# A change to a kernel

A Trainium2 kernel in raw Bass. Each change is traced through the code before it is run; then its result is given, and at the end why.

## The inputs

From the reference program:

~~~python
D_MODEL = 1024
BATCH = 1
SEQ = 256
DEPTH = 2
HEAD_DIM = 64
N_HEADS = D_MODEL // HEAD_DIM
D_MIX = N_HEADS * HEAD_DIM
H_A = N_HEADS // 2
H_B = N_HEADS - H_A
H_C = N_HEADS // 2
H_D = N_HEADS - H_C
D_FF = 256 * ((8 * D_MODEL + 3 * 256 - 1) // (3 * 256))
FFN_RES_WEIGHT = 0.5
Q_BLOCK = 128
MOBA_BLOCK = 256
MOBA_TOPK = 3
MOBA_Q_BLOCK = 64
DILATED_BRANCHES = ((128, 1), (512, 4), (2048, 16))
ROPE_THETA = 10000.0
RMS_EPS = 1e-6
N_EVEN = (DEPTH + 1) // 2
N_ODD = DEPTH // 2
DEPTH_2 = 1
NORM_EPS = 1e-6
PLE_DIM = 256
RW_HEADS = 8
RW_HEAD_DIM = 64
RW_WIDTH = RW_HEADS * RW_HEAD_DIM
RW_DECAY_LORA = 64
RW_ICLR_LORA = 64
RW_GATE_LORA = 128
RW_GN_EPS = 64e-5
RW_COLS = 3 * RW_WIDTH + 2 * RW_DECAY_LORA + 2 * RW_ICLR_LORA + RW_GATE_LORA
MLA_HEADS = 8
MLA_NOPE_DIM = 64
MLA_ROPE_DIM = 32
MLA_V_DIM = 64
MLA_QK_DIM = MLA_NOPE_DIM + MLA_ROPE_DIM
MLA_Q_RANK = 256
MLA_KV_RANK = 128
MLA_COLS = MLA_Q_RANK + MLA_KV_RANK + MLA_ROPE_DIM
N_BRANCHES = 2
def setup_inputs(seed=0):
    out = dict(first_inputs(seed))
    for name, value in second_inputs(seed + 1).items():
        if name != "x":
            out[name + "_2"] = value
    return out
def setup_inputs(seed=0):
    import zlib
    import numpy as np
    out = dict(_drawn_inputs(seed))
    spreads = {}
    factors = {'norm_ffn1': 2.891,
     'g_q_b': 7.936,
     'g_k_b': 8.0,
     'b_f': 3.716,
     'g_q_c': 6.557,
     'g_k_c': 6.888,
     'g_q_d': 8.0,
     'g_k_d': 8.0,
     'norm_ffn2': 3.442,
     'rw_w2_2': 64.0,
     'rw_a0_2': 3.967,
     'rw_k_k_2': 28.072,
     'rw_k_a_2': 8.646,
     'rw_gn_w_2': 26.584,
     'rw_gn_b_2': 64.0,
     'mla_g_qa_2': 8.0,
     'mla_g_kva_2': 5.497,
     'g_ple_2': 63.96,
     'rw_r_k_2': 5.367,
     'g_ffn_2': 8.0,
     'peer_u_2': 2.873}
    for name, (base, spread) in spreads.items():
        noise = np.random.default_rng([zlib.crc32(name.encode()), seed]).standard_normal(out[name].shape)
        drawn = base * np.exp(spread * noise) if base else spread * noise
        out[name] = __import__('jax').numpy.asarray(drawn.astype(out[name].dtype))
    for name, factor in factors.items():
        out[name] = (out[name] * factor).astype(out[name].dtype)
    return out
~~~

## The kernel

This version passes the check below. Parts that the changes do not touch are left out, as marked.

~~~python
from contextlib import ExitStack
import concourse.bass as bass
import numpy as np
from concourse import mybir
F32 = mybir.dt.float32
U32 = mybir.dt.uint32
F32R = mybir.dt.float32r
I32 = mybir.dt.int32
ACT = mybir.ActivationFunctionType
ALU = mybir.AluOpType
AX = mybir.AxisListType
P = 128
T = 256
D = 1024
KC = D // P
HD = 64
# ... lines 17 to 19 left out
EPS = 1e-6
N_KEYS = 128
NEG = -1.0e30
DECAY = float(np.exp(-0.5))
GN_EPS = 64e-5
# ... lines 25 to 32 left out
    VEC[_name] = _n
    _n += _w
NVEC = _n
CON = {}
_n = 0
# ... lines 38 to 44 stand in the diff
NCON = _n
NFIRST = CON["ident"]
def constants():
    c = np.zeros((P, NCON), np.float32)
    def put(name, value):
        value = np.asarray(value, np.float32)
        c[: value.shape[0], CON[name] : CON[name] + value.shape[1]] = value
    i = np.arange(P)
    row, col = i[:, None], i[None, :]
    put("ident", row == col)
    put("ones", np.ones((P, P)))
    put("heads", (row // HD) == (col // HD))
    put("suffix", -8.0 * (row >= col))
    put("after", -8.0 * np.ones((P, P)))
    tri = np.where(col <= row, 0.0, NEG)
    put("causal", np.concatenate([tri, np.zeros((P, P)), tri], 1))
    def branches(dist):
        n = ((dist >= 0) & (dist <= 128)).astype(int) + ((dist >= 0) & (dist % 4 == 0)) + ((dist >= 0) & (dist % 16 == 0))
        return np.where(n > 0, 8.0 * np.log(np.maximum(n, 1)), NEG)
    put("dilated", np.concatenate([branches(row - col), branches(128 + row - col), branches(row - col)], 1))
    inv = (1.0 / (np.float32(10000.0) ** (np.arange(0, HD, 2, dtype=np.float32) / np.float32(HD)))).astype(np.float32)
    ang = (np.arange(T, dtype=np.float32)[:, None] * inv[None, :]).astype(np.float32).astype(np.float64)
    put("cos", np.tile(np.cos(ang).T, (4, 1)))
    put("sin", np.tile(np.sin(ang).T, (4, 1)))
    turn = np.zeros((P, P))
    for h in (0, HD):
        for j in range(32):
            turn[h + 32 + j, h + j] = -1.0
            turn[h + j, h + 32 + j] = 1.0
    put("turn", turn)
    turn = np.zeros((P, 32))
    for j in range(16):
        turn[64 + 16 + j, j] = -1.0
# ... lines 78 to 90 stand in the diff
    put("inv", v)
    put("eps", np.tile(np.array([[EPS, GN_EPS, 1e-24, 0.0]]), (P, 1)))
    put("count", np.tile(np.arange(16)[None, :], (P, 1)))
    put("one", np.ones((P, 1)))
    return c
def pack_vectors(inputs):
    v = np.zeros((P, NVEC), np.float32)
    for name, at in VEC.items():
        a = np.asarray(inputs[name])
        if name.startswith("g_") and a.size == HD:
            v[:HD, at : at + 1] = a.reshape(HD, 1)
            v[HD:, at : at + 1] = a.reshape(HD, 1)
# ... lines 103 to 106 left out
def build(nc, A, out):
    ctx = ExitStack()
    with ctx:
        sb = lambda name, shape, dt=F32: ctx.enter_context(nc.sbuf_tensor(name + "_sb", shape, dt))
        sem = lambda name: ctx.enter_context(nc.semaphore(name))
# ... lines 112 to 118 left out
        con = sb("con", [P, NCON])
# ... lines 120 to 128 left out
        bank = [ctx.enter_context(nc.psum_tensor(f"bank{b}", [P, 512], F32)) for b in range(8)]
        def view(at, *shape, dt=None):
            n = int(np.prod(shape))
            assert at + n <= ARENA
            v = arena[:, at : at + n]
            if dt is not None:
                v = v.bitcast(dt)
            names = "abcde"[: len(shape)]
            if len(shape) == 1:
                return v
            return v.rearrange(f"p ({' '.join(names)}) -> p {' '.join(names)}", **{n_: s for n_, s in zip(names[1:], shape[1:])})
        C = lambda name, w, off=0: con[:, CON[name] + off : CON[name] + off + w]
        V = lambda name, c=0: vec[:, VEC[name] + c : VEC[name] + c + 1]
        ident = C("ident", P)
# ... lines 143 to 149 left out
        full = [sem(f"bank{b}_full") for b in range(8)]
# ... lines 151 to 153 left out
        def S(name):
            if name not in named:
                named[name] = sem(name)
            return named[name]
# ... lines 158 to 185 left out
        fill_of, fills = {}, [0] * 8
        def plan(label, b):
            fills[b] += 1
            assert label not in fill_of, label
            fill_of[label] = (b, fills[b])
        def fill_begin(pe, label):
            b, n = fill_of[label]
            if n > 1:
                pe.wait_ge(free[b], n - 1)
            return bank[b]
        def fill_end(ins, label):
            ins.then_inc(full[fill_of[label][0]], 1)
        def take(eng, label):
            b, n = fill_of[label]
            eng.wait_ge(full[b], n)
            return bank[b]
        def give(ins, label):
            ins.then_inc(free[fill_of[label][0]], 1)
        def filled(eng, label):
            b, n = fill_of[label]
            eng.wait_ge(full[b], n)
        def emptied(eng, label):
            b, n = fill_of[label]
            eng.wait_ge(free[b], n)
# ... lines 210 to 216 left out
        at = {}
# ... lines 218 to 335 left out
        VM = view(19744, 2, 8, HD + 1)
# ... lines 337 to 346 left out
        AR = view(9984, 8, 2, 2, P)
# ... lines 348 to 352 left out
        KD = view(24320, 8, T)
        KK = view(26368, 4, T)
        G2 = [sgate, hT]
        VTM = view(27392, 2, 512)
        BTM = sq[:, 0:4, :].rearrange("p a b -> p (a b)").rearrange("p (d n) -> p d n", d=2)
# ... lines 358 to 366 stand in the diff
        UU = [view(26880 + 128 * u, P) for u in range(4)]
        ST = view(1024, 8, P)
        LORA = [view(8960, 512), view(9472, 512), view(27648, 512)]
        MG = view(9984, 8, T)
        MT = view(12032, 8, T)
        WAVES = [(0, 0), (1, 1), (0, 1), (1, 0)]
        HTOK = view(0, 2, D)
        SC = [view(2048, 16, P), view(4096, 16, P)]
        QP = view(6144, 4, T)
        ACC = [view(6144, D), view(2048, D)]
# ... lines 377 to 391 left out
        RINV = view(10624, 16)
        EIDX = view(10640, 2, P, dt=U32)
        DOTS = view(10896, 2, P)
        WT = view(11152, 2, P)
        PEX = view(11408, 2, P)
# ... lines 397 to 403 stand in the diff
        UNITS = [(tb, h) for tb in range(2) for h in range(8)]
        FIRST_HEADS = 6
        PIN = view(25216, 2, T)
        KEYS = view(25728, 16, P)
# ... lines 408 to 452 left out
        for w in range(4):
            for u in range(4):
                for e in range(2):
                    plan(("gram", w, u, e), 4 * e + u)
            for l in range(7):
                for u in range(4):
                    plan(("W", w, l, u), u)
# ... lines 460 to 467 stand in the diff
                plan(("O", w, u), u)
            if w < 2:
                for u in range(4):
                    plan(("ST", w, u), 4 + u)
        for j in range(2):
# ... lines 473 to 505 left out
        def _(sp):
# ... lines 507 to 511 left out
            def ffn(f):
                gate, up, down = ffn_w[f]
                def part(kind, g, i=0):
                    k = at["ffn", f] + place(kind, g)
                    n0 = i * 512 + g * 256
                    if kind == "down":
                        fetch(k, slot(k, 2, D), down[bass.ds(n0, 256), :].rearrange("(k p) n -> p k n", p=P), i)
# ... lines 519 to 545 left out
            cols = [(256 * s, 256 * s + 256) for s in range(9)] + [(2304, 2336)]
# ... lines 547 to 569 left out
        def _(pe):
            owed = [0]
            owed_pairs = [0]
            def mm(dst, lhsT, rhs, start, stop_, loose=False):
                return pe.matmul(dst, lhsT, rhs, start=start, stop=stop_, skip_group_check=loose)
# ... lines 575 to 595 left out
            def ffn(f, n):
                base, base_s = CHUNKS * f, SPLIT0["ffn", f]
                def gate_up(c, i):
# ... lines 599 to 601 left out
                    for j, kind in enumerate(("gate", "up")):
# ... lines 603 to 605 left out
                        lo = wlo(kind, g).rearrange("p (k n) -> p k n", k=KC)
                        cols = slice(s * P, (s + 1) * P)
# ... lines 608 to 617 left out
                def down(c, i):
# ... lines 619 to 623 left out
                    lo = wlo("down", g).rearrange("p (k n) -> p k n", k=2)[:, c % 2, :]
                    for m in range(KC):
                        cols = slice(m * P, (m + 1) * P)
# ... lines 627 to 736 left out
            def stick_scores(p):
# ... lines 738 to 740 left out
                for e in range(2):
                    q, k = head(QK, 0, 2 * p + e), head(QK, 8, 2 * p + e)
                    mm(b[e][:, T : T + P], k[:, P:T], q[:, P:T], False, False, loose=True).then_inc(S("z_ready"), 1)
# ... lines 744 to 776 left out
            def layer(l):
# ... lines 778 to 780 left out
                for s in range(QKV_SLOTS):
# ... lines 782 to 784 left out
                    for half, label in enumerate(chunks_of(l, s)):
                        b = fill_begin(pe, label)
                        cols = slice(half * P, (half + 1) * P)
# ... lines 788 to 908 left out
            def recurrence():
# ... lines 910 to 912 left out
                for d in range(2):
                    for hp in range(4):
                        for j, name in enumerate(("lw", "la")):
# ... lines 916 to 923 left out
                for j in range(2):
                    b = fill_begin(pe, ("kkss", j))
                    pe.wait_ge(S("kksq_ready"), 1)
                    fill_end(mm(b[:, 0:512], C("heads", P), sq[:, 2 * j : 2 * j + 2, :].rearrange("p a b -> p (a b)"), True, True),
                             ("kkss", j))
                for j in range(4):
                    c, half = j // 2, j % 2
                    b = fill_begin(pe, ("vtm", j))
                    for i in range(2):
                        ins = pe.transpose(b[:, i * P : (i + 1) * P], US[:, 8 + 2 * half + i, c * P : (c + 1) * P], ident)
# ... lines 934 to 936 left out
                for j in range(8):
                    d = j // 4
                    b = fill_begin(pe, ("bkt", j))
                    pe.transpose(b[:, 0:P], BT[:, j, d, :], ident)
                    fill_end(pe.transpose(b[:, P : 2 * P], KT[:, j, d, :], ident), ("bkt", j))
                pe.wait_ge(S("bonus_in_ready"), 4)
                for j in range(2):
                    b = fill_begin(pe, ("bonus", j))
                    fill_end(mm(b[:, 0:512], C("heads", P), US[:, 4 + 2 * j : 6 + 2 * j, :].rearrange("p a b -> p (a b)"), True, True),
# ... lines 946 to 951 left out
                for w, (d, c) in enumerate(WAVES):
                    for u in range(4):
                        j = 4 * d + u
                        for e in range(2):
                            ps = slice(64 * e, 64 * e + 64)
                            b = fill_begin(pe, ("gram", w, u, e))
# ... lines 958 to 1001 stand in the diff
                        b = fill_begin(pe, ("O", w, u))
                        emptied(pe, ("U", w, u))
                        if w >= 2:
                            mm(b[:, 0:P], ST[:, j, :], AR[:, j, c, 1, :], True, False, loose=True)
                        for e in range(2):
                            o = b[64 * e : 64 * e + 64, 0:P]
                            mm(o, VTM[:, c, u * P + e * HD : u * P + (e + 1) * HD], M4[u][:, e, 3, :], w < 2, False, loose=w >= 2)
                            ins = mm(o, UU[u][:, e * HD : (e + 1) * HD], M4[u][:, e, 1, :], False, True, loose=w >= 2)
                        fill_end(ins, ("O", w, u))
                    if w < 2:
                        for u in range(4):
                            b = fill_begin(pe, ("ST", w, u))
                            for e in range(2):
                                ps = slice(64 * e, 64 * e + 64)
                                cols = slice(u * P + e * HD, u * P + (e + 1) * HD)
                                mm(b[ps, 0:HD], BTM[:, d, cols], UU[u][:, e * HD : (e + 1) * HD], True, False)
                                ins = mm(b[ps, 0:HD], KTM[:, d, cols], VTM[:, c, cols], False, True)
                            fill_end(ins, ("ST", w, u))
                for name in ("gmean", "gvar"):
                    for j in range(2):
# ... lines 1022 to 1028 left out
                        fill_end(mm(b[:, 0:512], C("heads", P), src[:, 2 * j : 2 * j + 2, :].rearrange("p a b -> p (a b)"), True, True),
# ... lines 1030 to 1159 left out
        def _(act):
            chain = Chain(act_done)
            act.dma_start(xT[:, :, :], rows(A["xT"])).then_inc(loaded_x, 16)
            act.dma_start(con[:, 0:NFIRST], A["con"][:, 0:NFIRST]).then_inc(loaded_c, 16)
# ... lines 1164 to 1167 left out
            def high(f, kind, g, i=0):
# ... lines 1169 to 1173 left out
                act.activation(whi(kind, g), ring[:, k % RING, :], ACT.Copy).then_inc(hi_ready, 1)
            def high_qkv(l, s):
# ... lines 1176 to 1179 left out
                act.activation(qhi(s), ring[:, k % RING, :], ACT.Copy).then_inc(hi_ready, 1)
            def norm(n):
# ... lines 1182 to 1197 left out
                if n <= 5:
                    for k in range(KC):
                        act.wait_ge(S("xraw_ready"), KC * n + k + 1)
                        act.activation(xh[:, k, :], sq[:, k, :], ACT.Copy).then_inc(xh_ready, 1)
            def ffn(f):
# ... lines 1203 to 1207 left out
                if f == 0:
                    act.dma_start(con[:, NFIRST:NCON], A["con"][:, NFIRST:NCON]).then_inc(S("masks_loaded"), 16)
                    act.dma_start(WF, rows(A["w_in_cd"][0])[:, :, 3 * D : 3 * D + 8]).then_inc(S("wf_loaded"), 16)
                    act.dma_start(small[0:8, 40:41], A["b_f"].rearrange("a n -> n a")).then_inc(S("bf_loaded"), 16)
                act.preload_act_table(ACT.Silu)
                def chunk(c, i=0):
# ... lines 1214 to 1216 left out
                    act.activation(HH[:, c % 2, :], hT[:, c % 2, :], ACT.Copy).then_inc(hh_ready, 1)
# ... lines 1218 to 1254 left out
            def stick_keep(p):
                zl = [ZL[2 * (p % 2) + e] for e in range(2)]
                for e in range(2):
                    act.wait_ge(S("z_ready"), 2 * p + e + 1)
                    act.activation(zl[e], bank[fill_of["z", 0, p, e][0]][:, 0:384], ACT.Abs).then_inc(S("abs_ready"), 1)
# ... lines 1260 to 1262 left out
                for e in range(2):
                    act.wait_ge(S("zexp_ready"), 2 * p + e + 1)
                    act.activation(zl[e], zl[e], ACT.Ln, bias=C("one", 1)).then_inc(S("ln_ready"), 1)
# ... lines 1266 to 1269 left out
            def layer(l):
# ... lines 1271 to 1300 left out
                if l == 1:
# ... lines 1302 to 1305 left out
                    act.activation(FG[0:8, 0, :], FG[0:8, 0, :], ACT.Ln, bias=C("one", 1)[0:8, :]).then_inc(S("fln_ready"), 1)
# ... lines 1307 to 1334 left out
            def gates(first, last):
                for m in range(first, last):
                    b = take(act, ("gate", m))
                    give(act.activation(GATES[:, m, :], b[:, 0:T], ACT.Copy), ("gate", m))
            def latent():
# ... lines 1340 to 1349 left out
                for h in range(8):
                    b = take(act, ("mq", h))
                    give(act.activation(QM[0:96, h, :], b[0:96, 0:T], ACT.Copy), ("mq", h))
                for h in range(8):
                    b = take(act, ("mk", h))
                    give(act.activation(KM[0:64, h, :], b[0:64, 0:T], ACT.Copy), ("mk", h))
# ... lines 1356 to 1358 left out
            def recurrence():
# ... lines 1360 to 1371 left out
                for hp in range(4):
                    b = take(act, ("lg", hp))
                    give(act.activation(G2[hp // 2][:, hp % 2, :], b[:, 0:T], ACT.Copy), ("lg", hp))
# ... lines 1375 to 1382 left out
                for d, (q, q_in, s) in enumerate(((CF, CE, 1.0), (CE, CF, -1.0))):
                    js = slice(4 * d, 4 * d + 4)
                    act.activation(BT[:, js, :, :], q[:, js, :, :], ACT.Exp, scale=-s).then_inc(S("expd_ready"), 1)
                    act.activation(AR[:, js, :, 0, :], q_in[:, js, :, :], ACT.Exp, scale=s).then_inc(S("expd_ready"), 1)
                    act.activation(AR[:, js, :, 1, :], q[:, js, :, :], ACT.Exp, scale=s).then_inc(S("expd_ready"), 1)
                act.activation(SSC, SSC, ACT.Exp).then_inc(S("carry_ready"), 1)
                gates(8, 16)
# ... lines 1390 to 1403 stand in the diff
                for j in range(2):
                    emptied(act, ("gmean", j))
                act.activation(sq[:, 0:4, :], YR, ACT.Square).then_inc(S("ysq_ready"), 1)
                for j in range(2):
                    b = take(act, ("gvar", j))
                    give(act.activation(sq[:, 4 + 2 * j : 6 + 2 * j, :].rearrange("p a b -> p (a b)"), b[:, 0:512], ACT.Sqrt,
                                        bias=eps(1), scale=1.0 / HD), ("gvar", j))
                for m in range(8):
                    b = take(act, ("br", 1, m))
                    give(act.activation(MT[:, m, :], b[:, 0:T], ACT.Copy), ("br", 1, m))
                act.dma_start(PIN, rows(A["pT"])).then_inc(S("p_loaded"), 16)
                act.dma_start(KEYS, A["sub_keys_t"].rearrange("h d k -> d h k")).then_inc(S("keys_loaded"), 16)
            def experts():
                def head_out(h):
                    for m in (2 * h, 2 * h + 1):
                        b = take(act, ("pq", m))
                        give(act.activation(QP[:, m % 4, :], b[:, 0:T], ACT.Copy), ("pq", m))
                    b = take(act, ("sc", h))
                    sc = b[:, 0:512].rearrange("p (t c k) -> p t c k", t=2, c=2)
                    act.activation(SC[0][:, 2 * h : 2 * h + 2, :], sc[:, 0, :, :], ACT.Copy)
                    give(act.activation(SC[1][:, 2 * h : 2 * h + 2, :], sc[:, 1, :, :], ACT.Copy), ("sc", h))
                for h in range(FIRST_HEADS):
                    head_out(h)
                    if h == 0:
                        for j in range(4):
                            b = take(act, ("htok", j))
                            give(act.activation(HTOK[:, j // 2, (j % 2) * 512 : (j % 2 + 1) * 512], b[:, 0:512], ACT.Copy), ("htok", j))
                for u, (tb, h) in enumerate(UNITS):
                    es = slice(16 * h, 16 * h + 16)
# ... lines 1433 to 1440 left out
                    for e in range(16):
# ... lines 1442 to 1444 left out
                        act.activation(DG[n % ND], ident, ACT.Copy, scale=WT[:, tb, 16 * h + e : 16 * h + e + 1]).then_inc(S("diag_ready"), 1)
                    if u == 0:
                        for m in range(FIRST_HEADS, 8):
                            head_out(m)
                        for m in range(8):
                            b = take(act, ("pp", m))
                            give(act.activation(PLE[:, m, :], b[:, 0:T], ACT.Copy), ("pp", m))
                    if h == 7:
                        act.wait_ge(S("v_used"), 128 * (tb + 1))
                        for half in range(2):
                            act.activation(ACC[tb][:, 512 * half : 512 * half + 512], bank[2 * tb + half][:, :],
                                           ACT.Copy).then_inc(S("sums_out"), 1)
# ... lines 1457 to 1478 left out
        def _(dve):
# ... lines 1480 to 1512 left out
            def ffn(f):
# ... lines 1514 to 1533 left out
                for m in range(4):
                    dve.wait_ge(y_ready, 4 * f + m + 1)
                    xs = xT[:, 2 * m : 2 * m + 2, :].rearrange("p a b -> p (a b)")
                    dve.scalar_tensor_tensor(out=xs, in0=bank[m][:, :], scalar=0.5, in1=xs, op0=ALU.mult,
                                             op1=ALU.add).then_inc(x_ready, 1)
# ... lines 1539 to 1543 left out
            def soft_max(l, i):
                for e in range(2):
# ... lines 1546 to 1554 left out
                    mask = C("dilated" if l == 1 and i < 4 else "causal", 384)
# ... lines 1556 to 1583 left out
            def stick_sum(p):
                for e in range(2):
# ... lines 1586 to 1588 left out
                    dve.tensor_tensor(ZL[j], ZL[j], ZR[j], ALU.add).then_inc(S("softplus_ready"), 1)
# ... lines 1590 to 1592 left out
            def layer(l):
# ... lines 1594 to 1604 left out
                def turn(i):
# ... lines 1606 to 1616 left out
                    dve.tensor_tensor(qk, qk, rot, ALU.add).then_inc(S("rope_ready"), 1)
                for s in range(QKV_SLOTS):
                    if s < 4:
                        for _, _, j in chunks_of(l, s):
# ... lines 1621 to 1623 left out
                            if j == 0:
                                dve.memset(VT[:, :, :, HD:], 1.0).then_inc(S("ones_ready"), 1)
# ... lines 1626 to 1656 left out
            def second_in():
# ... lines 1658 to 1660 left out
                for g in range(3):
# ... lines 1662 to 1667 left out
                    for m in range(5 * g, 5 * g + 5):
                        dve.scalar_tensor_tensor(out=US[:, m, :], in0=US[:, m, :], scalar=V("rw_mu_2", m),
                                                 in1=U0[:, m, 1 : T + 1], op0=ALU.mult, op1=ALU.add).then_inc(S("shifted"), 1)
            def latent():
# ... lines 1672 to 1674 left out
                link(dve.tensor_scalar(POSF[r, :], POSF[r, :], C("inv", 1)[r, :], None, ALU.mult))
                whole, hi, lo = 12582912.0, 6.28125, 0.0019353071795864769
# ... lines 1677 to 1693 left out
                for j in range(2):
                    b = take(dve, ("mv", j))
                    give(dve.tensor_copy(VM[:, j, :, 0:HD], b[:, 0:512].rearrange("p (a c) -> p a c", a=8)), ("mv", j))
                    if j == 0:
                        dve.memset(VM[:, :, :, HD:], 1.0).then_inc(S("ones_ready"), 1)
# ... lines 1699 to 1708 left out
                dve.tensor_tensor(QM[r, :, :], QM[r, :, :], TMPM[r, :, :], ALU.add).then_inc(S("mrope_ready"), 1)
# ... lines 1710 to 1714 left out
                dve.tensor_tensor(KM[r, :, :], KR[r, :].unsqueeze(1).broadcast_to([32, 8, T]),
                                  POSF[r, :].unsqueeze(1).broadcast_to([32, 8, T]), ALU.add).then_inc(S("mrope_ready"), 1)
                soft(2, 4)
            def recurrence():
# ... lines 1719 to 1723 left out
                for j in range(8):
                    for c in range(2):
                        ins = dve.tensor_tensor_scan(CF[:, j, c, :], C("ones", P), CE[:, j, c, :], 0.0, ALU.mult, ALU.add)
# ... lines 1727 to 1730 left out
                for buf in (CF, CE):
                    ins = dve.tensor_tensor(buf, buf, REF.unsqueeze(3).broadcast_to([P, 8, 2, P]), ALU.subtract)
                link(ins)
                dve.tensor_tensor(SSC, CF[:, :, 0, P - 1], REF[:, :, 1], ALU.add).then_inc(S("decay_ready"), 1)
# ... lines 1735 to 1748 left out
                for d in range(2):
                    js = slice(4 * d, 4 * d + 4)
# ... lines 1751 to 1753 left out
                    dve.tensor_tensor(AR[:, js, :, 0, :], AR[:, js, :, 0, :], kk4, ALU.mult)
                    dve.tensor_tensor(AR[:, js, :, 1, :], AR[:, js, :, 1, :], r4, ALU.mult).then_inc(S("ar_ready"), 1)
# ... lines 1756 to 1759 left out
                for j in range(4):
                    b = take(dve, ("vtm", j))
                    give(dve.tensor_copy(VTM[:, j // 2, (j % 2) * T : (j % 2 + 1) * T], b[:, 0:T]), ("vtm", j))
# ... lines 1763 to 1767 left out
                for j in range(2):
                    b = take(dve, ("bonus", j))
                    give(dve.tensor_tensor(flat(US[:, 2 * j : 2 * j + 2, :]), b[:, 0:512], flat(US[:, 8 + 2 * j : 10 + 2 * j, :]),
                                           ALU.mult), ("bonus", j))
                for j in range(2):
# ... lines 1773 to 1779 stand in the diff
                        for e in range(2):
                            b = take(dve, ("gram", w, u, e))
                            give(dve.tensor_tensor(M4[u][:, e, :, :].rearrange("p (k a) t -> p k a t", k=2),
                                                   b[:, 0:512].rearrange("p (k a t) -> p k a t", k=2, a=2), seen, ALU.mult),
                                 ("gram", w, u, e))
# ... lines 1785 to 1801 stand in the diff
                        if w < 2:
                            ins = dve.tensor_copy(y, b[:, 0:P])
                        else:
                            ins = dve.tensor_tensor(y, y, b[:, 0:P], ALU.add)
                        give(ins, ("O", w, u))
                    if w < 2:
                        for u in range(4):
                            j = 4 * d + u
                            b = take(dve, ("ST", w, u))
                            for e in range(2):
                                ps = slice(64 * e, 64 * e + 64)
                                ins = dve.tensor_scalar(ST[ps, j, ps], b[ps, 0:HD], SSC[ps, j : j + 1], None, ALU.mult)
                            give(ins, ("ST", w, u))
                for j in range(2):
# ... lines 1816 to 1819 left out
                    give(dve.scalar_tensor_tensor(out=ys, in0=b[:, 0:512], scalar=-1.0 / HD, in1=ys, op0=ALU.mult, op1=ALU.add),
# ... lines 1821 to 1825 left out
                for hp in range(4):
                    ins = dve.tensor_scalar(YR[:, hp, :], YR[:, hp, :], V("rw_gn_w_2", hp), V("rw_gn_b_2", hp), ALU.mult, ALU.add)
                link(ins)
                link(dve.tensor_tensor(YR, YR, US[:, 0:4, :], ALU.add))
# ... lines 1830 to 1833 left out
            def branches_out():
# ... lines 1835 to 1838 left out
                for m in range(8):
# ... lines 1840 to 1842 left out
                    dve.tensor_tensor(MG[:, m, :], MG[:, m, :], MT[:, m, :], ALU.add).then_inc(S("merged"), 1)
                residual(("y", 2))
            def top16(scores, scratch, vals, idx):
                n = len(scores)
                for r in range(2):
                    src = scratch if r else scores
                    lo = slice(8 * r, 8 * r + 8)
                    for j in range(n):
                        ins = dve.max(vals[j][:, lo], src[j])
# ... lines 1852 to 1861 left out
            def best_sums(tb, heads):
# ... lines 1863 to 1876 left out
                count = C("count", 16).unsqueeze(1).broadcast_to([P, 16, 16])
# ... lines 1878 to 1956 left out
        def _(pool):
# ... lines 1958 to 1985 left out
            for j in range(8):
                emptied(pool, ("la", j // 4, j % 4))
                link(pool.tensor_scalar(KD[:, j, :], RATE[:, j, :], 1.0, V("rw_k_a_2", j % 4), ALU.subtract, ALU.mult))
                link(pool.tensor_scalar(KD[:, j, :], KD[:, j, :], 1.0, None, ALU.add))
                pool.tensor_tensor(KD[:, j, :], KD[:, j, :], US[:, 4 + j % 4, :], ALU.mult).then_inc(S("kd_ready"), 1)
            pool.wait_ge(S("kd_ready"), 8)
            pool.wait_ge(S("kk_ready"), 4)
            link(pool.tensor_tensor(US[:, 4:8, :], KD[:, 0:4, :], KD[:, 4:8, :], ALU.add))
            for hp in range(4):
# ... lines 1995 to 2012 stand in the diff
                if n >= len(row):
                    pool.wait_ge(S(used), n - len(row) + 1)
                pool.indirect_dma_start(out=row[n % len(row)], out_offset=None, in_=A[table][0],
                                        in_offset=bass.IndirectOffsetOnAxis(ap=EIDX[:, tb, 16 * h + e : 16 * h + e + 1], axis=0))\
                    .then_inc(S(f"{loaded}{n % len(row)}_loaded"), 16)
# ... lines 2018 to 2025 left out
def kernel(**inputs):
# ... lines 2027 to 2029 left out
    take = lambda name: np.ascontiguousarray(np.asarray(inputs[name]))
    arrays["xT"] = np.ascontiguousarray(take("x")[0].T)
    arrays["pT"] = np.ascontiguousarray(take("p_2")[0, 0].T)
    arrays["positions"] = take("positions_2")[0]
    keys = take("peer_sub_keys_2")[0].reshape(16, N_KEYS, P)
    arrays["sub_keys_t"] = np.ascontiguousarray(keys.transpose(0, 2, 1))
    arrays["con"] = constants()
# ... lines 2037 to 2047 left out
    out = nc.dram_tensor("out", (D, T), F32, kind="ExternalOutput").ap()
    build(nc, aps, out)
    r = run_bass_kernel_spmd(nc, [arrays], core_ids=[0])
    return np.ascontiguousarray(r.results[0]["out"].T)[None]
~~~

## The check

Each version is built for the chip and then run in the instruction-level simulator with its race detector on. The run must end, and the outputs must be finite and agree with the reference within bounds. A version can fail by a data race, a semaphore race, a deadlock, NaN or inf, wrong values, a read of memory that it has not written, or a refusal by the build. The simulator fills memory that was never written with NaN and refuses most reads of bytes that still belong to an earlier tile.

## Change 1, to the kernel above

~~~diff
--- before.py
+++ after.py
@@ -38,7 +38,7 @@
 for _name, _w in (
     ("ones", 128), ("eps", 4), ("ident", 128), ("heads", 128), ("suffix", 128), ("after", 128), ("causal", 384),
     ("dilated", 384), ("cos", 256), ("sin", 256), ("turn", 128), ("turn_mla", 32), ("seen", 512),
-    ("level", 2 * 7 * 128), ("inv", 1), ("count", 16), ("one", 1),
+    ("level", 2 * 6 * 64), ("eye", 64), ("inv", 1), ("count", 16), ("one", 1),
 ):
     CON[_name] = _n
     _n += _w
@@ -78,13 +78,15 @@
         turn[64 + j, 16 + j] = 1.0
     put("turn_mla", turn)
     put("seen", np.concatenate([row < col, row <= col, row > col, row >= col], 1))
-    level = np.zeros((P, 2, 7, P))
-    for l in range(7):
+    level = np.zeros((P, 2, 6, HD))
+    row64, col64 = row % HD, np.arange(HD)[None, :]
+    for l in range(6):
         n = 1 << l
-        same = (row // (2 * n)) == (col // (2 * n))
-        level[:, 0, l] = same & (row // n < col // n)
-        level[:, 1, l] = same & (row // n > col // n)
+        same = (row64 // (2 * n)) == (col64 // (2 * n))
+        level[:, 0, l] = same & (row64 // n < col64 // n)
+        level[:, 1, l] = same & (row64 // n > col64 // n)
     put("level", level.reshape(P, -1))
+    put("eye", row64 == col64)
     inv2 = (np.float32(10000.0) ** (-np.arange(0, 32, 2, dtype=np.float32) / np.float32(32))).astype(np.float32)
     v = np.zeros((P, 1))
     v[64:96, 0] = np.tile(inv2, 2)
@@ -358,9 +360,12 @@
         KTM = sq[:, 4:8, :].rearrange("p a b -> p (a b)").rearrange("p (d n) -> p d n", d=2)
         UNIT = 18176
         M4 = [view(UNIT + 2048 * u, 2, 4, P) for u in range(4)]
-        LV = [view(UNIT + 2048 * u + 1024, 2, P) for u in range(4)]
-        WW = [view(UNIT + 2048 * u + 1280, 2, P) for u in range(4)]
-        TNTT = [view(UNIT + 2048 * u + 1536, 2, 2, P) for u in range(4)]
+        LV = [[view(UNIT + 2048 * u + 1024 + P * j, 2, HD) for j in range(2)] for u in range(4)]
+        NC = [view(UNIT + 2048 * u + 1280, 2, HD) for u in range(4)]
+        WW = [view(UNIT + 2048 * u + 1408, 2, HD) for u in range(4)]
+        TNTT = [view(UNIT + 2048 * u + 1536, 2, 2, HD) for u in range(4)]
+        TO = [view(UNIT + 2048 * u + 1792, 2, HD) for u in range(4)]
+        HALF = [slice(0, HD), slice(HD, P)]
         SSC = small[:, 16:24]
         REF = small[:, 24:40].rearrange("p (a c) -> p a c", c=2)
         XX = [view(26368 + 128 * u, P) for u in range(4)]
@@ -397,7 +402,8 @@
         ND = 8
         DG = [view(11664 + P * j, P) for j in range(ND)]
         JUNK = [sq[:, 4 * j : 4 * j + 4, :].rearrange("p a b -> p (a b)") for j in range(2)]
-        spare = con[:, CON["causal"] : CON["causal"] + 3 * D]
+        spare = con[:, CON["heads"] : CON["heads"] + 3 * D]
+        assert CON["heads"] + 3 * D <= CON["inv"]
         UROW = [view(12688 + D * j, D) for j in range(7)]
         VROW = [view(12688 + D * j, D) for j in range(7, 12)] + [spare[:, D * j : D * (j + 1)] for j in range(3)]
         NU, NV = len(UROW), len(VROW)
@@ -460,8 +466,9 @@
                 if l:
                     for u in range(4):
                         plan(("TT", w, l, u), 4 + u)
-            for u in range(4):
-                plan(("X", w, u), u)
+                else:
+                    for u in range(4):
+                        plan(("X", w, u), u)
             for u in range(4):
                 plan(("U", w, u), 4 + u)
             for u in range(4):
@@ -958,44 +965,58 @@
                             ar = AR[ps, j, c, :, :].rearrange("p a b -> p (a b)")
                             mm(b[:, 0:T], BT[ps, j, c, :], ar, True, True)
                             fill_end(mm(b[:, T : 2 * T], KT[ps, j, c, :], ar, True, True), ("gram", w, u, e))
+                    early, late = HALF[d], HALF[1 - d]
                     for l in range(7):
                         for u in range(4):
                             b = fill_begin(pe, ("W", w, l, u))
-                            pe.wait_ge(S("level_ready"), 28 * w + 4 * l + u + 1)
+                            if l < 6:
+                                pe.wait_ge(S("level_ready"), 28 * w + (2 * u + 2 if l == 0 else 4 + 4 * l + u + 1))
                             if l:
                                 emptied(pe, ("TT", w, l - 1, u) if l > 1 else ("W", w, 0, u))
                             for e in range(2):
-                                if l:
-                                    ins = mm(b[:, e * P : (e + 1) * P], LV[u][:, e, :], TNTT[u][:, 0, e, :], True, True)
-                                else:
-                                    ins = pe.transpose(b[:, e * P : (e + 1) * P], LV[u][:, e, :], ident)
+                                cols = HALF[e]
+                                if l == 6:
+                                    ins = mm(b[late, cols], M4[u][early, e, 0, late], TNTT[u][early, 0, e, :], True, True)
+                                    continue
+                                for ps in HALF:
+                                    if l:
+                                        ins = mm(b[ps, cols], LV[u][l % 2][ps, e, :], TNTT[u][ps, 0, e, :], True, True)
+                                    else:
+                                        ins = mm(b[ps, cols], LV[u][0][ps, e, :], ident[ps, ps], True, True)
                             fill_end(ins, ("W", w, l, u))
-                        if l:
+                        if l == 0:
                             for u in range(4):
-                                b = fill_begin(pe, ("TT", w, l, u))
-                                emptied(pe, ("W", w, l, u))
+                                j = 4 * d + u
+                                b = fill_begin(pe, ("X", w, u))
+                                if w >= 2:
+                                    emptied(pe, ("ST", w - 2, u))
+                                    mm(b[:, 0:P], AR[:, j, c, 0, :], ST[:, j, :], True, False, loose=True)
                                 for e in range(2):
-                                    if l < 6:
-                                        mm(b[:, e * P : (e + 1) * P], TNTT[u][:, 1, e, :], WW[u][:, e, :], True, True)
-                                    ins = mm(b[:, (2 + e) * P : (3 + e) * P], WW[u][:, e, :], TNTT[u][:, 1, e, :], True, True)
-                                fill_end(ins, ("TT", w, l, u))
-                    for u in range(4):
-                        j = 4 * d + u
-                        b = fill_begin(pe, ("X", w, u))
-                        if w >= 2:
-                            emptied(pe, ("ST", w - 2, u))
-                        if w >= 2:
-                            mm(b[:, 0:P], AR[:, j, c, 0, :], ST[:, j, :], True, False, loose=True)
-                        for e in range(2):
-                            ins = mm(b[:, e * HD : (e + 1) * HD], M4[u][:, e, 2, :],
-                                     VTM[:, c, u * P + e * HD : u * P + (e + 1) * HD], w < 2, True, loose=w >= 2)
-                        fill_end(ins, ("X", w, u))
+                                    ins = mm(b[:, e * HD : (e + 1) * HD], M4[u][:, e, 2, :],
+                                             VTM[:, c, u * P + e * HD : u * P + (e + 1) * HD], w < 2, True, loose=w >= 2)
+                                fill_end(ins, ("X", w, u))
+                            continue
+                        for u in range(4):
+                            b = fill_begin(pe, ("TT", w, l, u))
+                            emptied(pe, ("W", w, l, u))
+                            for e in range(2):
+                                if l == 6:
+                                    ins = mm(b[early, HALF[e]], WW[u][late, e, :], TNTT[u][late, 1, e, :], True, True)
+                                    continue
+                                for ps in HALF:
+                                    mm(b[ps, HALF[e]], TNTT[u][ps, 1, e, :], WW[u][ps, e, :], True, True)
+                                for ps in HALF:
+                                    ins = mm(b[ps, P + e * HD : P + (e + 1) * HD], WW[u][ps, e, :], TNTT[u][ps, 1, e, :], True, True)
+                            fill_end(ins, ("TT", w, l, u))
                     for u in range(4):
                         b = fill_begin(pe, ("U", w, u))
                         emptied(pe, ("X", w, u))
                         emptied(pe, ("TT", w, 6, u))
                         for e in range(2):
-                            ins = mm(b[:, e * HD : (e + 1) * HD], TNTT[u][:, 1, e, :], XX[u][:, e * HD : (e + 1) * HD], True, True)
+                            cols = HALF[e]
+                            mm(b[early, cols], TNTT[u][early, 1, e, :], XX[u][early, cols], True, True)
+                            mm(b[late, cols], TNTT[u][late, 1, e, :], XX[u][late, cols], True, False)
+                            ins = mm(b[late, cols], TO[u][early, e, :], XX[u][early, cols], False, True)
                         fill_end(ins, ("U", w, u))
                     for u in range(4):
                         j = 4 * d + u
@@ -1390,14 +1411,20 @@
                 for m in (14, 15):
                     emptied(act, ("gate", m))
                 act.activation(GATES, GATES, ACT.Sigmoid).then_inc(S("gates_ready"), 1)
-                for w in range(4):
-                    for l in range(1, 7):
-                        for u in range(4):
-                            b = take(act, ("W", w, l, u))
-                            give(act.activation(WW[u].rearrange("p a b -> p (a b)"), b[:, 0:T], ACT.Copy), ("W", w, l, u))
+                for w, (d, c) in enumerate(WAVES):
+                    for u in range(4):
+                        emptied(act, ("gram", w, u, 0))
+                        emptied(act, ("gram", w, u, 1))
+                        for ps in HALF:
+                            act.activation(NC[u][ps, :, :], M4[u][ps, :, 0, ps], ACT.Copy).then_inc(S("blocks_ready"), 1)
                     for u in range(4):
                         b = take(act, ("X", w, u))
                         give(act.activation(XX[u], b[:, 0:P], ACT.Copy), ("X", w, u))
+                    for l in range(1, 7):
+                        ps = HALF[1 - d] if l == 6 else slice(0, P)
+                        for u in range(4):
+                            b = take(act, ("W", w, l, u))
+                            give(act.activation(WW[u][ps, :, :].rearrange("p a b -> p (a b)"), b[ps, 0:P], ACT.Copy), ("W", w, l, u))
                     for u in range(4):
                         b = take(act, ("U", w, u))
                         give(act.activation(UU[u], b[:, 0:P], ACT.Copy), ("U", w, u))
@@ -1773,7 +1800,7 @@
                     emptied(dve, ("bonus", j))
                 link(dve.memset(ST, 0.0))
                 dve.wait_ge(S("carry_ready"), 1)
-                eye = ident.unsqueeze(1).broadcast_to([P, 2, P])
+                eye = C("eye", HD).unsqueeze(1).broadcast_to([P, 2, HD])
                 for w, (d, c) in enumerate(WAVES):
                     seen = C("seen", 2 * P, 2 * P * d).rearrange("p (a b) -> p a b", a=2).unsqueeze(1).broadcast_to([P, 2, 2, P])
                     for u in range(4):
@@ -1785,17 +1812,20 @@
                     for l in range(7):
                         for u in range(4):
                             if l == 0:
-                                dve.wait_ge(S("level_ready"), 28 * w + u + 1)
-                                dve.tensor_tensor(TNTT[u][:, 1, :, :], LV[u], eye, ALU.add)
+                                dve.wait_ge(S("level_ready"), 28 * w + 2 * u + 2)
+                                dve.tensor_tensor(TNTT[u][:, 1, :, :], LV[u][0], eye, ALU.add)
                                 b = take(dve, ("W", w, 0, u))
-                                give(dve.tensor_tensor(TNTT[u][:, 0, :, :], b[:, 0:T].rearrange("p (a b) -> p a b", a=2), eye, ALU.add),
+                                give(dve.tensor_tensor(TNTT[u][:, 0, :, :], b[:, 0:P].rearrange("p (a b) -> p a b", a=2), eye, ALU.add),
                                      ("W", w, 0, u))
-                            else:
-                                b = take(dve, ("TT", w, l, u))
-                                half = TNTT[u].rearrange("p a e t -> p (a e t)")
-                                lo = 0 if l < 6 else 2 * P
-                                emptied(dve, ("TT", w, l - 1, u) if l > 1 else ("W", w, 0, u))
-                                give(dve.tensor_tensor(half[:, lo:512], half[:, lo:512], b[:, lo:512], ALU.add), ("TT", w, l, u))
+                                continue
+                            b = take(dve, ("TT", w, l, u))
+                            if l == 6:
+                                ps = HALF[d]
+                                give(dve.tensor_copy(TO[u][ps, :, :].rearrange("p e t -> p (e t)"), b[ps, 0:P]), ("TT", w, l, u))
+                                continue
+                            forms = TNTT[u].rearrange("p a e t -> p (a e t)")
+                            emptied(dve, ("TT", w, l - 1, u) if l > 1 else ("W", w, 0, u))
+                            give(dve.tensor_tensor(forms, forms, b[:, 0:T], ALU.add), ("TT", w, l, u))
                     for u in range(4):
                         b = take(dve, ("O", w, u))
                         y = YR[:, u, c * P : (c + 1) * P]
@@ -1995,18 +2025,29 @@
                 link(pool.tensor_scalar(US[:, 4 + hp, :], US[:, 4 + hp, :], V("rw_r_k_2", hp), None, ALU.mult))
                 pool.tensor_tensor(US[:, 4 + hp, :], US[:, hp, :], US[:, 4 + hp, :], ALU.mult).then_inc(S("bonus_in_ready"), 1)
             for w, (d, c) in enumerate(WAVES):
-                for l in range(7):
+                for l in range(6):
+                    mask = C("level", HD, (6 * d + l) * HD).unsqueeze(1).broadcast_to([P, 2, HD])
+                    if l == 0:
+                        pool.wait_ge(S("bonus_in_ready"), 4)
+                        if w:
+                            pool.wait_ge(S("level_ready"), 28 * w)
+                    if l == 1:
+                        pool.wait_ge(S("level_ready"), 28 * w + 8)
                     for u in range(4):
                         if l == 0:
                             emptied(pool, ("gram", w, u, 0))
                             emptied(pool, ("gram", w, u, 1))
+                            for ps in HALF:
+                                pool.tensor_tensor(LV[u][0][ps, :, :], M4[u][ps, :, 0, ps], mask[ps, :, :], ALU.mult)\
+                                    .then_inc(S("level_ready"), 1)
+                            continue
+                        if l == 1:
+                            pool.wait_ge(S("blocks_ready"), 8 * w + 2 * u + 2)
                         else:
-                            b, n = fill_of["W", w, l - 1, u]
-                            pool.wait_ge(full[b], n)
-                            if l == 1:
+                            filled(pool, ("W", w, l - 2, u))
+                            if l == 2:
                                 emptied(pool, ("W", w, 0, u))
-                        mask = C("level", P, (7 * d + l) * P).unsqueeze(1).broadcast_to([P, 2, P])
-                        pool.tensor_tensor(LV[u], M4[u][:, :, 0, :], mask, ALU.mult).then_inc(S("level_ready"), 1)
+                        pool.tensor_tensor(LV[u][l % 2], NC[u], mask, ALU.mult).then_inc(S("level_ready"), 1)
             def rows_in(u, e, table, row, used, loaded):
                 tb, h = UNITS[u]
                 n = 16 * u + e
~~~

### Trace

1. The hunks in order.
- Constants: `level` shrinks from 1792 to 768 columns and `eye` adds 64. The masks are rebuilt on 64-wide blocks.
- Views: `LV` becomes two buffers per unit; `NC`, `TO` and `HALF` are new; `WW` and `TNTT` shrink.
- `spare` starts at `heads` instead of `causal`.
- Plan: X on bank u moves to directly after W level 0.
- PE: W, TT and U become 64-row products, and X moves earlier.
- ACT: `NC` copies with `blocks_ready`, X first, level 6 on one half.
- DVE: `eye`, narrower `TNTT`, a `TO` copy.
- Pool: six levels, the level 0 product split in two, `LV[u][l % 2]`.

2. Constant offsets: ones 0, eps 128, ident 132, heads 260, suffix 388, after 516, causal 644, dilated 1028, cos 1412, sin 1668, turn 1924, turn_mla 2052, seen 2084, level 2596, eye 3364, inv 3428. `spare` ends at 260+3072 = 3332, so the assert against 3428 holds. The newly covered names are heads, suffix and after. The last printed read of `heads` is the gmean/gvar product. Gathers into `spare` need `EIDX`, computed from scores that PE makes after the recurrence, so that read is behind them. Unprinted readers of these names in the expert phase cannot be checked. `eye` arrives with `con[:, NFIRST:NCON]`, like `level`.

3. Views of unit u, relative to its 2048 columns: M4 0–1024, LV 1024–1280, NC 1280–1408, WW 1408–1536, TNTT 1536–1792, TO 1792–1920. No overlap. Unit 3 begins at 24320, exactly where `KD` lies. Can ACT's early `NC[3]` write hit a live `KD`? ACT waits for gram to be emptied. DVE empties gram only after taking "bonus", whose product waits `bonus_in_ready` 4, after Pool's KD sum. The order exists.

4. `XX` at 26368 overlaps `KK` (26368–27392), and X now comes earlier. The printed DVE use, `kk4` into `AR`, precedes the gram products, and ACT writes `XX` only after DVE has emptied gram. Later waves: ACT took U(w-1,u) before X(w,u), so PE has finished reading the old `XX`.

5. Count of `level_ready`. Wave 0: level 0 gives 2 per unit, 8 in all; levels 1–5 give 4 each, total 28. PE waits 2u+2 at level 0: 2, 4, 6, 8. At l=1, u=0 it waits 9, the ninth increment. At l=3, u=2 it waits 4+12+3 = 19, and Pool's count there is 8+8+3 = 19. At l=5, u=3 it waits 28. Wave 3 adds 84. Level 6 reads M4 and has no such wait, correctly. `blocks_ready` adds 8 per wave, and Pool waits 8w+2u+2.

6. Bank order for u: gram e=0, W0, X, W1 to W6, O; for 4+u: gram e=1, TT1 to TT6, U, and ST in waves 0 and 1. PE issues W0 for all units, X for all, then W1 onward, equal to the plan. X waits for DVE to free W0; W1 waits for ACT to free X. Can ACT stall the chain? ACT makes all `NC` copies, needing only gram, and then takes X, needing W0. W0 needs Pool level 0, which needs only gram and earlier waves. DVE frees W0 without ACT. There is no cycle.

7. Reuse of LV. At l=2 Pool overwrites LV[0]; its readers are PE's W0 and DVE's first `eye` add. `filled(pool, ("W", w, l - 2, u))` and `emptied(pool, ("W", w, 0, u))` cover both. At l=3, W1 has been read; at l=5, W3. At w+1, level 0 waits for gram(w+1), which DVE makes after taking O(w), behind W4. LV[1] at l=1 is held by `blocks_ready`, itself behind gram(w+1), so W5 is past.

8. Reuse of M4. Its readers in wave w are Pool level 0, ACT's `NC`, and PE's X, W6 and O. DVE rewrites it after taking O(w). Pool's read is behind DVE's `level_ready` wait. ACT's read reaches DVE through `blocks_ready`, Pool, W1 and TT1. `NC`'s own rewrite stands behind level 5, W5 and O.

9. Algebra. M4 kind 0 is masked s<t for d=0, so it holds N transposed. Level 0: `LV^T @ ident` on each half gives N, and adding `eye` gives I+N in both forms. Levels 1–5 compute T+T N T inside each half. Level 6, d=0: lhsT is M4[early, late], rhs T_early, out N_off·T_early on late partitions. TT6 is (N_off T_e)^T T_l^T on early partitions, which DVE copies to `TO[early]`. U_late = T_l X_l + TO^T X_early, the block inverse. For d=1 the mask is s>t and early = HALF[1], consistent. The mask offset (6d+l)*64 matches the (2,6,64) layout.

10. Unwritten bytes. W6 writes b[late, 0:128] and ACT reads that; TT6 writes b[early, 0:128] and DVE reads that; U reads WW-derived `TO[early]` only. The TT layout is 0:128 for form 0 and 128:256 for form 1, matching `p (a e t)`. Every W below 6 fills both halves and both heads.

11. Accumulation bits. In U the late half runs start=True, stop False, then start=False, before e=1 starts. The Trainium skill's PSUM page says a start clears a bank over the quadrants written; e=0 is finished when e=1 clears it, so no partial sum is lost.

12. Row tiles. In U, `TNTT[u][late, 1, e, :]` runs from rows `late` and the next product from rows `early`, both into b[late, cols]. Is that a collision? The same page says writes from different row tiles into one bank and quadrant raise an error on the chip, and software must separate them. No wait stands between them. W and TT pair row tiles in different quadrants, which was measured clean for two engines but is not settled for row tiles. The TensorE page says matmuls start and complete in program order, so values accumulate properly if only queue order is modelled. Whether the check's detector treats two products on one queue as unordered is not shown. This stays open, possible rather than certain.

13. Legality. Operands start at partition 0 or 64, and lhsT and rhs share rows. Pool touches only SBUF. DVE's `LV[u][0]` and `eye` both start at partition 0. ACT copies keep their partitions.

14. Weighing. Counts, bank order, reuse and algebra all close. The riskiest new access is the pair of row-tile products into b[late] in U. Queue order on the tensor engine gives the right sum; a detector for row tiles would call it a bank conflict. A pass is expected, with a data race as the main alternative. The early `XX` and `NC` writes close on the gram wait.

Verdict before the run: it passes the check (chance of passing: 66 in 100).

### Result

The version failed with a data race.

~~~text
PsumBankConflict: PSUM bank conflict (core 0): PE WRITE(bank4) and the earlier PE WRITE(bank4) both use PSUM bank 4, partitions 64-95, and nothing orders them: the earlier instruction is PE instruction #8744 and engine PE is only synchronized with PE instructions through #8736. PSUM collision: two Tensor Engine matmuls from different row tiles (stationary operands at SBUF partitions 64 and 0, tiling mode 64x64) write the same PSUM bank quadrant (partitions 64-127 and 64-127) without ordering. The PE array runs different row tiles of one tiling mode concurrently; on trn2 this is NRT error 1004 (PSUM_COLLISION) at 4 or more fp32 columns per matmul and silently wrong sums at 1-2 columns.
Prior Instruction I-6792 :  PE Matmult out=[dt.float32@bank4_set+32768:[[512, 64], [1, 64]]] in=[dt.float32@arena_sb_set+1844992:[[28416, 64], [1, 64]], dt.float32@arena_sb_set+1838464:[[28416, 64], [1, 64]]] start_tensor_calc=True stop_tensor_calc=False tile_size=(64, 64) tile_position=(64, 64) 
Current Instruction I-6793 :  PE Matmult out=[dt.float32@bank4_set+32768:[[512, 64], [1, 64]]] in=[dt.float32@arena_sb_set+26368:[[28416, 64], [1, 64]], dt.float32@arena_sb_set+19968:[[28416, 64], [1, 64]]] start_tensor_calc=False stop_tensor_calc=True tile_size=(64, 64) tile_position=(0, 64) 
~~~

## Trying a fix

Step 12 left this pair open. I-6792 is the `TNTT[u][late, 1, e, :]` product (stationary partition 64), I-6793 the `TO[u][early, e, :]` product (partition 0), both into bank4 partitions 64-127 with no wait. The same clash recurs from e=0 to e=1. One full-row product per head needs both blocks in one stationary tile.

~~~diff
--- before.py
+++ after.py
@@ -1016,6 +1016,5 @@
                             cols = HALF[e]
                             mm(b[early, cols], TNTT[u][early, 1, e, :], XX[u][early, cols], True, True)
-                            mm(b[late, cols], TNTT[u][late, 1, e, :], XX[u][late, cols], True, False)
-                            ins = mm(b[late, cols], TO[u][early, e, :], XX[u][early, cols], False, True)
+                            ins = mm(b[late, cols], TO[u][:, e, :], XX[u][:, cols], True, True)
                         fill_end(ins, ("U", w, u))
                     for u in range(4):
@@ -1821,5 +1820,6 @@
                             b = take(dve, ("TT", w, l, u))
                             if l == 6:
-                                ps = HALF[d]
+                                ps, rest = HALF[d], HALF[1 - d]
+                                dve.tensor_copy(TO[u][rest, :, :], TNTT[u][rest, 1, :, :])
                                 give(dve.tensor_copy(TO[u][ps, :, :].rearrange("p e t -> p (e t)"), b[ps, 0:P]), ("TT", w, l, u))
                                 continue
~~~

The late half becomes one 128-row product, TO^T X_early + T_l X_late, so its quadrants see a single row tile for both heads. The added copy follows the take of TT level 6, which stands behind the level 5 add through W6, and the give on the next DVE copy covers it. No count or space changes. The early product stays in other quadrants. The remaining risk is a fault hidden in U, later waves or the reuse of `spare`. Chance of passing: 85 in 100.

The patched version passed the check.

The run confirms that the pair of row tiles in U was the fault and that no second one stood behind it in this check; the patched version was not run on a chip. The patch cures the fault: the late half is now one full-height product. It gives up the split of that half into two 64-row products and adds a DVE copy per unit and wave.

## Why change 1 failed

The deciding rule is on the Trainium skill's PSUM page and in the message: different row tiles of one tiling mode may not write one bank and quadrant unordered, and program order on the tensor engine is not enough. Before the change U was one 128-row product per head, so the terms were summed inside the array and no second row tile existed.

A run of the failing version on the chip can be expected to fail too: the page measured error 1004 at four or more columns, and these products have 64.

The trace in hindsight. Step 12 reached the place and quoted the rule: "writes from different row tiles into one bank and quadrant raise an error on the chip". It then left the pair open because "Whether the check's detector treats two products on one queue as unordered is not shown", and step 14 leaned on "Queue order on the tensor engine gives the right sum". The PSUM page puts the synchronization on software and reports error 1004 for just such pairs, so program order of matmuls does not answer it, and it does not assure the right sum that step 14 counted on.

The printed code settled the rest: the stationary operands start in different halves for either value of d, the outputs share `b[late, cols]`, and nothing waits between. The pair is issued on every schedule, so "possible rather than certain" was too weak. Step 12 also missed the pair between the heads, which the patched version removes as well.

Step 11 looked at the accumulation bits, which are a separate matter: they do not settle whether two row tiles collide.

To carry over. When a full-height matmul is split into products over different partition ranges of the operands, compare the row tiles, which the stationary start partitions give, of the products that write one PSUM bank and quadrant. If they are different row tiles of one tiling mode and nothing waits between them, it is a collision even on one queue, accumulation included.
